# A change to a kernel

A Trainium2 kernel in Tile for eight cores. Each change is traced through the code before it is run; then its result is given, and at the end why.

## The inputs

From the reference program:

~~~python
D_MODEL = 1024
BATCH = 1
SEQ = 128
DEPTH = 2
DEC_BATCH = 1
DEC_SEQ = 512
PAST_LEN = 128
GRID_W = 64
W_A = D_MODEL // 2
N_POOL_GROUPS = 4
POOL_GROUP = W_A // N_POOL_GROUPS
POOL_HALF = (1, 2, 4, 8)
N_HEADS_B = 8
HEAD_DIM_B = (D_MODEL // 2) // N_HEADS_B
W_B = N_HEADS_B * HEAD_DIM_B
WIN_H = 8
WIN_W = 16
W_C = D_MODEL // 2
W_D = D_MODEL // 2
CONV_C = 3
CONV_D = 31
N_EVEN = (DEPTH + 1) // 2
N_ODD = DEPTH // 2
IN_EVEN = 2 * W_A + 4 * W_B
IN_ODD = 4 * W_C + 3 * W_D
EPS = 1e-6
kernel_name = "hybrid_pool_natten_conv_dit_step"
_drawn_inputs = setup_float32
def setup_float32(seed: int = 0) -> dict:
    key = jax.random.key(0)
    ks = jax.random.split(key, 24)
    nrm = lambda k, s: jax.random.normal(k, s, jnp.float32)
    D = D_MODEL
    return {
        "x_prompt": nrm(ks[0], (BATCH, SEQ, D)),
        "x_sample": nrm(ks[1], (DEC_BATCH, DEC_SEQ, D)),
        "cache_k": nrm(ks[2], (DEC_BATCH, N_EVEN, N_HEADS_B, PAST_LEN, HEAD_DIM_B)),
        "cache_v": nrm(ks[3], (DEC_BATCH, N_EVEN, N_HEADS_B, PAST_LEN, HEAD_DIM_B)),
        "c": nrm(ks[4], (DEC_BATCH, D)),
        "c_ctx": nrm(ks[5], (D,)),
        "norm_g": 1.0 + 0.02 * nrm(ks[6], (DEPTH, D)),
        "w_mod": 0.5 * D ** -0.5 * nrm(ks[7], (DEPTH, D, 3 * D)),
        "b_mod": 0.02 * nrm(ks[8], (DEPTH, 3 * D)),
        "w_in_even": D ** -0.5 * nrm(ks[9], (N_EVEN, D, IN_EVEN)),
        "w_pool": POOL_GROUP ** -0.5 * nrm(ks[10], (N_EVEN, N_POOL_GROUPS, POOL_GROUP, POOL_GROUP)),
        "pool_scale": 1.0 + 0.1 * nrm(ks[11], (N_EVEN, W_A)),
        "rpb": 0.1 * nrm(ks[12], (N_EVEN, N_HEADS_B, 2 * WIN_H - 1, 2 * WIN_W - 1)),
        "w_out_even": (W_A + W_B) ** -0.5 * nrm(ks[13], (N_EVEN, W_A + W_B, D)),
        "w_in_odd": D ** -0.5 * nrm(ks[14], (N_ODD, D, IN_ODD)),
        "conv_c": CONV_C ** -0.5 * nrm(ks[15], (N_ODD, CONV_C, W_C)),
        "conv_d": CONV_D ** -0.5 * nrm(ks[16], (N_ODD, CONV_D, W_D)),
        "conv_d_b": 0.02 * nrm(ks[17], (N_ODD, W_D)),
        "ln_g": 1.0 + 0.02 * nrm(ks[18], (N_ODD, W_D)),
        "ln_b": 0.02 * nrm(ks[19], (N_ODD, W_D)),
        "w_out_odd": (W_C + W_D) ** -0.5 * nrm(ks[20], (N_ODD, W_C + W_D, D)),
        "final_g": 1.0 + 0.02 * nrm(ks[21], (D,)),
    }
def setup_float32(seed=0):
    import zlib
    import numpy as np
    out = dict(_drawn_inputs(seed))
    spreads = {}
    factors = {'cache_k': 6.021,
     'cache_v': 5.076,
     'norm_g': 2.86,
     'pool_scale': 3.759,
     'rpb': 64.0,
     'conv_d_b': 26.039,
     'ln_g': 64.0,
     'ln_b': 64.0,
     'final_g': 7.36}
    for name, (base, spread) in spreads.items():
        noise = np.random.default_rng([zlib.crc32(name.encode()), seed]).standard_normal(out[name].shape)
        drawn = base * np.exp(spread * noise) if base else spread * noise
        out[name] = __import__('jax').numpy.asarray(drawn.astype(out[name].dtype))
    for name, factor in factors.items():
        out[name] = (out[name] * factor).astype(out[name].dtype)
    return out
def setup_inputs():
    return {k: jnp.asarray(v).astype(jnp.bfloat16) for k, v in setup_float32(0).items()}
~~~

## The kernel

This version passes the check below. Parts that the changes do not touch are left out, as marked.

~~~python
from contextlib import ExitStack
import numpy as np
import ml_dtypes
import concourse.bass as bass
from concourse import mybir
from concourse.libnrt import PhysicalAddress, logical_to_physical_core_id
from concourse.replica_groups import get_dma_mask_from_physical
BF = mybir.dt.bfloat16
F32 = mybir.dt.float32
ACT = mybir.ActivationFunctionType
OP = mybir.AluOpType
NEG = -1.0e30
EPS = 1e-6
def input_shard_spec():
    ax = ("core_a", "core_b", "hbm")
    return {
        "w_mod": (None, None, ax),
        "b_mod": (None, ax),
        "rpb": (None, ax, None, None),
        "cache_k": (None, None, ax, None, None),
        "cache_v": (None, None, ax, None, None),
        "pool_scale": (None, ax),
    }
# ... lines 24 to 31 left out
    ident = np.eye(128)
# ... lines 33 to 72 left out
def kernel(tc, ins, outs):
    nc = tc.nc
    out_p, out_s, out_k, out_v = outs
    V, S, G, T = nc.vector, nc.scalar, nc.gpsimd, nc.tensor
    groups = [list(range(8))]
    c_shared = nc.inline_tensor(_shared_consts(), name="c_shared")
    c_pool = nc.inline_tensor(_pool_consts(), name="c_pool")
    c_core = nc.inline_tensor(_core_consts(), name="c_core")
    rpb_pad = nc.dram_tensor("rpb_pad", (768,), BF)
    early = {"vec", "vecm", "wmod0", "wmod1", "xr", "we", "rpt", "braw", "kc_r", "vc", "wpl", "psc", "pm", "cdr", "th", "sil",
             "silT", "vcol", "mine0", "junk0", "junk1", "dg", "hT", "ss", "rs", "kT", "qT", "uv", "vx", "hsc", "sg", "tg", "kcT", "bm",
             "att", "pT", "abP", "send", "vec2"} | {f"P{b}" for b in range(5)} | {f"PT{b}" for b in range(5)}
    late = {"x1", "woo", "xg", "sq", "rsr", "rsp", "rsd", "rsbb", "h1", "hc", "s5", "tb", "act", "cs", "cx", "tgc", "sgc", "bg", "tgd", "sgd",
            "z", "zq", "st4", "lnd", "lnb", "zc", "zl", "tz", "dz", "x2", "x1c", "zw", "sq2", "fr", "fr2", "ya0", "ya1", "ya2", "ya3"}
    with ExitStack() as ctx:
        sb = ctx.enter_context(tc.sbuf_pool(name="sb", bufs=1))
        pp = ctx.enter_context(tc.psum_pool(name="ps", bufs=1))
        se = tc.sbuf_pool(name="se", bufs=1)
        pools = {"early": se.__enter__()}
        def st(shape, dt=BF, name=None, tag=None):
            if name in early:
                p = pools["early"]
            elif name in late:
                if "late" not in pools:
                    se.__exit__(None, None, None)
                    pools["late"] = ctx.enter_context(tc.sbuf_pool(name="sl", bufs=1, reuse_waits="tile"))
                p = pools["late"]
            else:
                p = sb
            return p.tile(shape, dt, name=name, tag=tag or name)
        def bank(name, dt=F32, tag=None):
            return pp.tile([128, 512 if dt == F32 else 1024], dt, name=name, tag=tag or name)
        pid = nc.sync.partition_id()
        ctx.enter_context(tc.manual_schedule())
        def after(inst, dep):
            tc.add_manual_dep(inst.ins, dep.ins.name, mybir.DependencyInfo(mybir.DependencyClass.Sync, mybir.DependencyReason.DATA), reason="dma order")
            return inst
# ... lines 110 to 118 left out
        ident, flip = cst[:, 0:128], cst[:, 128:256]
# ... lines 120 to 132 left out
        kc_r = st([128, 64], name="kc_r")
# ... lines 134 to 137 left out
        every1 = st([128, 8, 6], F32, name="every1")
# ... lines 139 to 144 left out
        hsc = st([128, 1], F32, name="hsc")
# ... lines 146 to 150 left out
        vx = st([128, 4, 64], name="vx")
        P = [st([128, 384], name=f"P{b}") for b in range(5)]
# ... lines 153 to 161 left out
        S.activation(out=th[:], in_=vec[0:16, :], func=ACT.Tanh, scale=0.5)
        V.tensor_scalar(out=th[:], in0=th[:], scalar1=1.0, scalar2=0.5, op0=OP.add, op1=OP.mult)
        sil = st([16, 128], name="sil")
        V.tensor_mul(out=sil[:], in0=th[:], in1=vec[0:16, :])
        pst = bank("pst", BF, tag="b0")
        T.transpose(out=pst[:, 0:16], in_=sil[:], identity=ident[0:16, 0:16])
        silT = st([128, 2, 8], name="silT")
        V.tensor_copy(out=silT[:].rearrange("p a b -> p (a b)"), in_=pst[:, 0:16])
        pst2 = bank("pst2", BF, tag="b1")
        T.transpose(out=pst2[:, 0:22], in_=vecm[:], identity=ident[0:22, 0:22])
        vcol = st([128, 22], F32, name="vcol")
        V.tensor_copy(out=vcol[:], in_=pst2[:, 0:22])
# ... lines 174 to 176 left out
        T.transpose(out=pcd[:, 0:124], in_=cdr[:], identity=ident[0:124, 0:124])
        cw = st([128, 4, 31], F32, name="cw")
        V.tensor_scalar(out=cw[:], in0=pcd[:, 0:124].rearrange("p (t k) -> p k t", k=4), scalar1=0.5, scalar2=None, op0=OP.mult)
# ... lines 180 to 191 left out
        V.tensor_copy(out=cwb[:], in_=cw[:])
        dd_ops = [(j, t) for j in range(4) for t in range(0, 31, 4)][:30]
        def dd(n):
            for j, t in dd_ops[:n]:
                diags_pool(j, t, min(t + 4, 31))
            del dd_ops[:n]
        def open_collective(outs_, n=1):
            cm = tc.collective(replica_groups=groups, shared_outs=outs_, sems=n)
            return cm, cm.__enter__()
        def modulation(l, tag, every, cm, c):
            pm_ = bank(f"pmod{l}", tag=tag)
            for j in range(3):
                for k in range(8):
                    T.matmul(pm_[:, 2 * j:2 * j + 2], lhsT=wmod[l][:, k, 128 * j:128 * j + 128], rhs=silT[:, :, k], start=(k == 0), stop=(k == 7))
            mine = st([128, 3, 2], F32, name=f"mine{l}")
            V.tensor_tensor(out=mine[:], in0=pm_[:, 0:6].rearrange("p (j c) -> p j c", c=2), in1=bmod[:, l, :].unsqueeze(2).to_broadcast([128, 3, 2]), op=OP.add)
            (recv,) = c.sems
            inc = c.remote_dma_broadcast_einops(every[:], mine[:].rearrange("p j c -> p (j c)"), remote_sem=recv, repeat="R p f -> S p R f")
            c.wait_inc(recv, inc, acquire=[every[:]])
            cm.__exit__(None, None, None)
            return c.last_trigger
        def mod_tables(l, every):
            ev = every[:].rearrange("p r f -> p (r f)").rearrange("p (k c) -> p k c", c=2)
            Gt = st([128, 8, 2], F32, name=f"G{l}")
            V.scalar_tensor_tensor(out=Gt[:], in0=ev[:, 8:16, :], scalar=1.0, in1=ng[:, l, :].unsqueeze(2).to_broadcast([128, 8, 2]), op0=OP.add, op1=OP.mult)
            return ev[:, 0:8, :], Gt, ev[:, 16:24, :]
        wcount = [0]
        def warm(tag, n):
            wcount[0] += 1
            w_ = bank(f"warm{wcount[0]}", tag=tag)
            for _ in range(n):
                T.matmul(w_[:, :], lhsT=ident, rhs=cst[:, 256:768], start=True, stop=True)
        junk = [st([128, 1024], name=f"junk{m}") for m in range(2)]
        hT = st([128, 8, 640], name="hT")
        ss = st([128, 5], F32, name="ss")
        rs = st([128, 5], F32, name="rs")
        dg = st([128, 5, 2, 128], name="dg")
        def sq_act(i):
            S.activation(out=junk[0][:], in_=xr[:, i, :], func=ACT.Square, accum_out=ss[:, i:i + 1])
        def sq_dve(i):
            V.scalar_tensor_tensor(out=junk[1][:], in0=xr[:, i, :], scalar=1.0, in1=xr[:, i, :], op0=OP.mult, op1=OP.mult, accum_out=ss[:, i:i + 1])
# ... lines 233 to 238 left out
        def normT(out, i, k):
            for m in range(2):
                T.matmul(out, lhsT=xr[:, i, 128 * k:128 * k + 128], rhs=dg[:, i, m, :], start=(m == 0), stop=(m == 1))
# ... lines 242 to 254 left out
        dgs(2)
        def evac(n, out, in_, sc, bi):
            if n % 2 == 0:
                V.tensor_scalar(out=out, in0=in_, scalar1=sc, scalar2=bi, op0=OP.mult, op1=OP.add)
            else:
                S.activation(out=out, in_=in_, func=ACT.Identity, scale=sc, bias=bi)
        wm_ = bank("warm0", tag="b6")
        for _ in range(8):
            T.matmul(wm_[:, 0:256], lhsT=ident, rhs=cst[:, 0:256], start=True, stop=True)
        ptp = [bank("ptp0", tag="b4"), bank("ptp1", tag="b5")]
        for k in range(8):
            normT(ptp[k // 4][:, 128 * (k % 4):128 * (k % 4) + 128], 4, k)
        pts = {}
        def transposes(ks, tags):
            for k, t in zip(ks, tags):
                pts[k] = bank(f"pts{k}", tag=t)
            for i in range(4):
                for k in ks:
                    normT(pts[k][:, 128 * i:128 * i + 128], i, k)
        for k, t in enumerate(("b0", "b1", "b2", "b3", "b6")):
            pts[k] = bank(f"pts{k}", tag=t)
        def rows(i):
# ... lines 277 to 285 left out
        we = st([128, 8, 448], name="we")
# ... lines 287 to 289 left out
        after(nc.sync.dma_start(out=we[:, :, 192:256], in_=wie[:, :, bass.ds(pid * 64 + 1536, 64)]), trig0)
# ... lines 291 to 302 left out
        cc = st([128, 562], name="cc")
# ... lines 304 to 313 left out
        bulk = []
        HOLD = 5
        def bulk_load(out, in_):
            i = nc.sync.dma_start(out=out, in_=in_)
            if len(bulk) < HOLD:
                if len(bulk) >= 2:
                    after(i, bulk[-2])
            elif len(bulk) >= HOLD + 3:
                after(i, bulk[-3])
            bulk.append(i)
        woe = st([128, 8, 1024], name="woe", tag="woe")
        for k in range(0, 8, 4):
            for q in range(2):
                bulk_load(woe[64 * q:64 * q + 64, k:k + 4, :], ins["w_out_even"][0, 512 * q + 64 * k:512 * q + 64 * k + 256].rearrange("(k p) f -> p k f", p=64))
        wio = st([128, 8, 3584], name="wio")
        wio_v = ins["w_in_odd"][0].rearrange("(k p) f -> p k f", p=128)
        blocks = {"bd": 2560, "ad": 2048, "gd": 3072, "gc": 1536, "cc": 512, "xc": 1024, "bc": 0}
        for o in blocks.values():
            for k in range(0, 8, 4):
                bulk_load(wio[:, k:k + 4, o:o + 512], wio_v[:, k:k + 4, o:o + 512])
        sh0, G0, gate0 = mod_tables(0, every0)
        for k in range(8):
            evac(k, hT[:, k, 512:640], ptp[k // 4][:, 128 * (k % 4):128 * (k % 4) + 128], G0[:, k, 1:2], sh0[:, k, 1:2])
        transposes((5,), ("misc",))
        transposes((6,), ("b4",))
        transposes((7,), ("b5",))
        for k in range(8):
            evac(k, hT[:, k, 0:512], pts[k][:, :], G0[:, k, 0:1], sh0[:, k, 0:1])
        kT = st([64, 640], name="kT")
        qT = st([64, 640], name="qT")
        kcT = st([64, 128], name="kcT")
        bm = st([128, 640], name="bm")
        mk = cst[:, 256:896]
        def bslice(o, j0, j1):
            n = (j1 - j0) * 8
            V.tensor_tensor(out=bm[:, o:o + n].rearrange("p (j r) -> p j r", r=8), in0=braw[:, :, j0:j1].rearrange("p r j -> p j r"), in1=mk[:, o:o + n].rearrange("p (j r) -> p j r", r=8), op=OP.add)
        pq = bank("pq", tag="b0")
        pq2 = bank("pq2", tag="b1")
        for k in range(8):
            T.matmul(pq2[:, 0:128], lhsT=we[:, k, 192:320], rhs=hT[:, k, 512:640], start=(k == 0), stop=(k == 7))
            T.matmul(pq[:, :], lhsT=we[:, k, 192:320], rhs=hT[:, k, 0:512], start=(k == 0), stop=(k == 7))
        bslice(0, 8, 32)
        bslice(192, 8, 32)
        S.activation(out=kT[:, 512:640], in_=pq2[0:64, 0:128], func=ACT.Copy)
        V.tensor_scalar(out=qT[:, 512:640], in0=pq2[64:128, 0:128], scalar1=0.125, scalar2=None, op0=OP.mult)
        S.activation(out=kT[:, 0:512], in_=pq[0:64, :], func=ACT.Copy)
        V.tensor_scalar(out=qT[:, 0:512], in0=pq[64:128, :], scalar1=0.125, scalar2=None, op0=OP.mult)
        uv = st([128, 5, 256], name="uv")
        def uv_rows(i, tag):
            n = 256 if i == 4 else 192
            pu = bank(f"pu{i}", tag=tag)
            for k in range(8):
                T.matmul(pu[:, 0:n], lhsT=hT[:, k, 128 * i:128 * i + 128], rhs=we[:, k, 0:n], start=(k == 0), stop=(k == 7))
            S.activation(out=uv[:, i, 0:n], in_=pu[:, 0:n], func=ACT.Copy)
        att = st([128, 5, 4], F32, name="att")
        PT = [st([128, 384], name=f"PT{b}") for b in range(5)]
        pab = [None, None]
        ps_, pt_ = {}, {}
        def scores(b, tag):
            ps = ps_[b] = bank(f"psS{b}", tag=tag)
            q = qT[:, 128 * b:128 * b + 128]
            if b == 4:
                T.matmul(ps[:, 0:128], lhsT=q, rhs=kT[:, 512:640], start=True, stop=True)
                return
            T.matmul(ps[:, 0:128], lhsT=q, rhs=kcT[:], start=True, stop=True)
            if b == 0:
                pieces, bo = ((128, 0, 192),), 0
            elif b == 3:
                pieces, bo = ((128, 384, 512), (256, 320, 384)), 448
            else:
                pieces, bo = ((128, 128 * b, 128 * b + 192), (320, 128 * b - 64, 128 * b)), 192
            w = 320 if b in (0, 3) else 384
            T.matmul(ps[:, 128:w], lhsT=flip, rhs=bm[:, bo:bo + w - 128], start=False, stop=False, skip_group_check=True)
            for m, (po, k0, k1) in enumerate(pieces):
                T.matmul(ps[:, po:po + k1 - k0], lhsT=q, rhs=kT[:, k0:k1], start=False, stop=(m == len(pieces) - 1), skip_group_check=True)
        def softmax(b):
            w = {4: 128, 0: 320, 3: 320}.get(b, 384)
            ps, a = ps_[b], att[:, b]
            V.tensor_reduce(out=a[:, 0:1], in_=ps[:, 0:w], axis=mybir.AxisListType.X, op=OP.max, negate=True)
            S.activation(out=P[b][:, 0:w], in_=ps[:, 0:w], func=ACT.Exp, bias=a[:, 0:1], accum_out=a[:, 1:2])
        def softnorm(b):
            w = {4: 128, 0: 320, 3: 320}.get(b, 384)
            a = att[:, b]
            V.reciprocal(out=a[:, 2:3], in_=a[:, 1:2])
            V.tensor_scalar(out=P[b][:, 0:w], in0=P[b][:, 0:w], scalar1=a[:, 2:3], scalar2=None, op0=OP.mult)
        def ptrans(b, tag):
            pt = bank(f"pt{b}", BF, tag=tag)
            n = 1 if b == 4 else 3
            for m in range(n):
                T.transpose(out=pt[:, 128 * m:128 * m + 128], in_=P[b][:, 128 * m:128 * m + 128], identity=ident)
            V.tensor_copy(out=PT[b][:, 0:128 * n], in_=pt[:, 0:128 * n])
        def pv(b):
            if b == 4:
                T.matmul(pab[1][64:128, 0:128], lhsT=uv[:, 4, 128:192], rhs=PT[4][:, 0:128], start=True, stop=True)
                return
            o = pab[0][64:128, 128 * b:128 * b + 128]
            T.matmul(o, lhsT=vc[:], rhs=PT[b][:, 0:128], start=True, stop=False)
            T.matmul(o, lhsT=uv[:, b, 128:192], rhs=PT[b][:, 128:256], start=False, stop=False)
            T.matmul(o, lhsT=vx[:, b, :], rhs=PT[b][:, 256:384], start=False, stop=True)
        sg = st([128, 640], name="sg")
        tg = st([128, 640], name="tg")
        pg_ = {}
        def gates(o, n, tag):
            pg = bank(f"pg{o}", tag=tag)
            for k in range(8):
                T.matmul(pg[:, 0:n], lhsT=we[:, k, 320:448], rhs=hT[:, k, o:o + n], start=(k == 0), stop=(k == 7))
            S.activation(out=tg[:, o:o + n], in_=pg[:, 0:n], func=ACT.Tanh, scale=0.5)
            pg_[o] = pg
        def gates_fin(o, n):
            V.tensor_scalar(out=tg[:, o:o + n], in0=tg[:, o:o + n], scalar1=1.0, scalar2=hsc[:, 0:1], op0=OP.add, op1=OP.mult)
            V.tensor_tensor(out=sg[:, o:o + n], in0=tg[:, o:o + n], in1=pg_[o][:, 0:n], op=OP.mult)
        pT = st([128, 640], name="pT")
        def pool(o, n, tag):
            pl = bank(f"pl{o}", tag=tag)
            if o == 0:
                for i in range(4):
                    T.matmul(pl[:, 0:512], lhsT=uv[:, i, 0:128], rhs=pm[:, 512 * i:512 * i + 512], start=(i == 0), stop=(i == 3))
            else:
                T.matmul(pl[:, 0:128], lhsT=uv[:, 4, 0:128], rhs=pm[:, 2048:2176], start=True, stop=True)
            S.activation(out=pT[:, o:o + n], in_=pl[:, 0:n], func=ACT.Copy)
        def pool_out(o, n):
            T.matmul(pab[0 if o == 0 else 1][0:64, 0:n], lhsT=wpl[:], rhs=pT[:, o:o + n], start=True, stop=True)
        def vx_fill(*copies):
            for (d, b, s_, i) in copies:
                G.tensor_copy(out=vx[d:d + 64, b, :], in_=uv[s_:s_ + 64, i, 128:192])
        pkc = bank("pkc", BF, tag="b2")
        T.transpose(out=pkc[0:64, 0:128], in_=kc_r[:], identity=ident)
        V.tensor_copy(out=kcT[:], in_=pkc[0:64, 0:128])
        bslice(384, 0, 8)
        bslice(448, 8, 24)
        bslice(576, 0, 8)
        uv_rows(4, "b4")
        scores(4, "b3")
        softmax(4)
        scores(0, "b2")
        softmax(0)
        uv_rows(0, "b5")
        softnorm(4)
        scores(1, "b3")
        softmax(1)
        softnorm(0)
        V.tensor_scalar(out=hsc[0:64, :], in0=psc[:], scalar1=0.5, scalar2=None, op0=OP.mult)
        gates(0, 512, "b6")
        scores(2, "b2")
        ptrans(4, "b0")
        softmax(2)
        ptrans(0, "b1")
        softnorm(1)
        uv_rows(1, "b4")
        scores(3, "b3")
        gates_fin(0, 512)
        softmax(3)
        softnorm(2)
        uv_rows(2, "b5")
        pab[0] = bank("pab_s", tag="misc")
        pab[1] = bank("pab_p", tag="b6")
        ptrans(1, "b0")
        pv(4)
        softnorm(3)
        vx_fill((0, 0, 0, 1), (64, 1, 64, 0))
        uv_rows(3, "b4")
        pv(0)
        ptrans(2, "b1")
        trig1 = modulation(1, "b5", every1, *open_collective([every1[:]]))
        vx_fill((0, 1, 0, 2), (64, 2, 64, 1), (0, 3, 64, 2))
        vx_fill((0, 2, 0, 3))
        gates(512, 128, "b2")
        ptrans(3, "b0")
        pv(1)
        pool(512, 128, "b4")
        pv(2)
        pool(0, 512, "b3")
        sh1, G1, gate1 = mod_tables(1, every1)
        gates_fin(512, 128)
        pv(2)
        pool_out(512, 128)
        V.tensor_tensor(out=abP[:, 15:143], in0=sg[:, 512:640], in1=pab[1][:, 0:128], op=OP.mult)
        a = abP[:, 0:46]
        V.tensor_copy(out=send[:, :, 0:46], in_=bass.AP(tensor=a.tensor, offset=a.offset, ap=[list(a.ap[0]), [16, 8], [1, 46]]))
        pv(3)
        pool_out(0, 512)
        gb0 = st([128, 8, 140], name="gb0")
        gb1 = st([128, 8, 80], name="gb1")
        Gb = st([128, 8, 140], name="Gb")
        Sb = st([128, 8, 140], name="Sb")
        aT = st([128, 8, 140], name="aT")
        cmA, cA = open_collective([aT[:]])
        vm = cc[:, 422:562]
        SEG = ((0, 46, 1, 0, 16), (46, 94, 0, 16, 64))
        for (o, n, q, o2, n2) in SEG:
            G.tensor_copy(out=gb0[:, :, o:o + n], in_=gate0[:, :, q:q + 1].to_broadcast([128, 8, n]))
        for (o, n, q, o2, n2) in SEG:
            vmb = vm[:, o:o + n].unsqueeze(1).to_broadcast([128, 8, n])
            G.tensor_tensor(out=Gb[:, :, o:o + n], in0=G1[:, :, q:q + 1].to_broadcast([128, 8, n]), in1=vmb, op=OP.mult)
            G.tensor_tensor(out=Sb[:, :, o:o + n], in0=sh1[:, :, q:q + 1].to_broadcast([128, 8, n]), in1=vmb, op=OP.mult)
        dd(3)
        V.tensor_tensor(out=send[:, :, 61:125].rearrange("p r c -> p c r"), in0=sg[:, 0:512].rearrange("p (c r) -> p c r", r=8), in1=pab[0][:, :].rearrange("p (c r) -> p c r", r=8), op=OP.mult)
        V.tensor_copy(out=send[:, 0:7, 125:140], in_=send[:, 1:8, 61:76])
        V.tensor_copy(out=send[:, 1:8, 46:61], in_=send[:, 0:7, 110:125])
        (recv,) = cA.sems
        inc = cA.remote_dma_broadcast_einops(aT[:], send[:], remote_sem=recv, rearrange="R p S f -> S p R f")
        cA.wait_inc(recv, inc, acquire=[aT[:]])
        cmA.__exit__(None, None, None)
        after(bulk[HOLD], cA.last_trigger)
        kv_all = st([128, 8, 128], name="kv_all")
        with tc.collective(replica_groups=groups, shared_outs=[kv_all[:]], sems=1) as c:
            (recv,) = c.sems
            inc = c.remote_dma_broadcast_einops(kv_all[:], uv[:, 4, 128:256], remote_sem=recv, repeat="R p f -> S p R f")
            c.wait_inc(recv, inc, acquire=[kv_all[:]])
        xo = st([128, 8, 140], name="xo")
        CG = ((0, 3), (3, 6), (6, 8))
        for g, (c0, c1) in enumerate(CG):
            px = bank(f"px{g}", tag=("b2", "b3", "b0")[g])
            for c_ in range(c0, c1):
                o = (c_ - c0) * 140
                T.matmul(px[:, o:o + 46], lhsT=xr[:, 4, 128 * c_:128 * c_ + 128], rhs=cc[:, 376:422], start=True, stop=True)
                for i in range(4):
                    T.matmul(px[:, o + 46:o + 140], lhsT=xr[:, i, 128 * c_:128 * c_ + 128], rhs=cc[:, 94 * i:94 * i + 94], start=(i == 0), stop=(i == 3))
            S.activation(out=xo[:, c0:c1, :].rearrange("p c t -> p (c t)"), in_=px[:, 0:140 * (c1 - c0)], func=ACT.Copy)
        dd(4)
        dC = st([128, 12, 128], name="dC")
        dF = st([128, 8, 128], name="dF")
        pcv = bank("pcv", BF, tag="b4")
        T.transpose(out=pcv[:, 0:32], in_=vec2[:], identity=ident[0:32, 0:32])
        v2 = st([128, 32], F32, name="v2")
        V.tensor_copy(out=v2[:], in_=pcv[:, 0:32])
        v2b = st([128, 12], F32, name="v2b")
        V.tensor_scalar(out=v2b[:], in0=v2[:, 0:12], scalar1=0.5, scalar2=None, op0=OP.mult)
        warm("b2", 6)
        x1 = st([128, 8, 140], name="x1")
        woo = st([128, 8, 1024], name="woo")
        woo_v = ins["w_out_odd"][0].rearrange("(k p) f -> p k f", p=128)
        for k in range(0, 8, 2):
            bulk_load(woo[:, k:k + 2, :], woo_v[:, k:k + 2, :])
        nc.sync.dma_start(out=out_v[0, 0].rearrange("h t d -> t h d"), in_=kv_all[:, :, 0:64])
        nc.sync.dma_start(out=out_k[0, 0].rearrange("h t d -> t h d"), in_=kv_all[:, :, 64:128])
        ya = [st([80, 8, 256], name=f"ya{q}") for q in range(4)]
        def ya_init(q):
            S.activation(out=ya[q][:, 1:8, :], in_=woe[0:80, 0:7, 0:256], func=ACT.Copy)
        ya_init(0)
        ya_init(1)
        xg = st([128, 8, 140], name="xg")
        sq = st([128, 8, 140], name="sq")
        pss = bank("pss", tag="misc")
        YG = ((0, 2), (2, 4), (4, 6), (6, 7), (7, 8))
        def stats(c0, c1):
            for c_ in range(c0, c1):
                for m in range(2):
                    T.matmul(pss[0:70, m:m + 1], lhsT=sq[:, c_, 70 * m:70 * m + 70], rhs=ones[:, 0:1], start=(c_ == 0 and m == 0), stop=(c_ == 7), skip_group_check=True)
        for g, (c0, c1) in enumerate(YG):
            py = bank(f"py{g}", tag=("b4", "b5", "b6", "b3", "b0")[g])
            n = 140 * (c1 - c0)
            for c_ in range(c0, c1):
                o = (c_ - c0) * 140
                for k in range(8):
                    T.matmul(py[:, o:o + 140], lhsT=woe[:, k, 128 * c_:128 * c_ + 128], rhs=aT[:, k, :], start=(k == 0), stop=(k == 7))
            fl = lambda t: t[:, c0:c1, :].rearrange("p c t -> p (c t)")
            V.tensor_tensor(out=fl(x1), in0=fl(gb0), in1=py[:, 0:n], op=OP.mult)
            V.tensor_tensor(out=fl(x1), in0=fl(x1), in1=fl(xo), op=OP.add)
            S.activation(out=fl(sq), in_=fl(x1), func=ACT.Square)
            if g > 1:
                stats(*YG[g - 2])
        warm("b2", 2)
        stats(*YG[3])
        stats(*YG[4])
        warm("b2", 4)
        ya_init(2)
        ya_init(3)
        rsr = st([70, 2], F32, name="rsr")
        rsp = st([70, 2], F32, name="rsp")
        rsd = st([70, 2, 70], name="rsd")
        V.tensor_scalar(out=rsr[:], in0=pss[0:70, 0:2], scalar1=1.0 / 1024, scalar2=EPS, op0=OP.mult, op1=OP.add)
        for c0, c1 in ((0, 2), (2, 6), (6, 8)):
            fl = lambda t: t[:, c0:c1, :].rearrange("p c t -> p (c t)")
            V.tensor_tensor(out=fl(xg), in0=fl(x1), in1=fl(Gb), op=OP.mult)
        G.tensor_tensor(out=rsp[:], in0=rsr[:], in1=mhalf[0:70, :].to_broadcast([70, 2]), op=OP.pow)
        prs = bank("prs", tag="b1")
        for m in range(2):
            V.tensor_scalar(out=rsd[:, m, :], in0=ident[0:70, 0:70], scalar1=rsp[:, m:m + 1], scalar2=None, op0=OP.mult)
            T.matmul(prs[:, 70 * m:70 * m + 70], lhsT=ones[0:70, :], rhs=rsd[:, m, :], start=True, stop=True)
        rsbb = st([128, 140], name="rsbb")
        V.tensor_copy(out=rsbb[:], in_=prs[:, 0:140])
        h1 = st([128, 8, 140], name="h1")
        hc = st([128, 8, 84], name="hc")
        warm("b2", 5)
        for E, c0, c1 in ((G, 6, 8), (V, 0, 2), (V, 2, 4), (V, 4, 6)):
            E.tensor_tensor(out=xg[:, c0:c1, :], in0=xg[:, c0:c1, :], in1=rsbb[:].unsqueeze(1).to_broadcast([128, c1 - c0, 140]), op=OP.mult)
            E.tensor_tensor(out=h1[:, c0:c1, :], in0=xg[:, c0:c1, :], in1=Sb[:, c0:c1, :], op=OP.add)
        V.tensor_copy(out=hc[:, :, 0:18], in_=h1[:, :, 14:32])
        V.tensor_copy(out=hc[:, :, 18:84], in_=h1[:, :, 60:126])
        for (o, n, q, o2, n2) in SEG:
            G.tensor_copy(out=gb1[:, :, o2:o2 + n2], in_=gate1[:, :, q:q + 1].to_broadcast([128, 8, n2]))
        dd(5)
        x1c = st([128, 8, 80], name="x1c")
        G.tensor_copy(out=x1c[:, :, 0:16], in_=x1[:, :, 15:31])
        G.tensor_copy(out=x1c[:, :, 16:80], in_=x1[:, :, 61:125])
        def proj(name, j, src, n, out):
            o = blocks[name] + 128 * j
            for k in range(8):
                T.matmul(out, lhsT=wio[:, k, o:o + 128], rhs=src[:, k, :], start=(k == 0), stop=(k == 7))
        def proj4(name, tag):
            p_ = bank("p" + name, tag=tag)
            for j in range(4):
                proj(name, j, hc, 84, p_[:, 84 * j:84 * j + 84])
            return p_
        s5 = st([128, 4, 5, 46], name="s5")
        tb = st([128, 4, 140], name="tb")
        for h in range(2):
            pb = bank(f"pbd{h}", tag="b0" if h else "b2")
            pa = bank(f"pad{h}", tag="b1" if h else "b3")
            for j in range(2):
                proj("bd", 2 * h + j, h1, 140, pb[:, 140 * j:140 * j + 140])
            S.activation(out=tb[:, 2 * h:2 * h + 2, :].rearrange("p c t -> p (c t)"), in_=pb[:, 0:280], func=ACT.Tanh, scale=0.5)
            for j in range(2):
                proj("ad", 2 * h + j, h1, 140, pa[:, 140 * j:140 * j + 140])
            pav = pa[:, 0:280].rearrange("p (c t) -> p c t", t=140)
            V.scalar_tensor_tensor(out=s5[:, 2 * h:2 * h + 2, 0, :], in0=tb[:, 2 * h:2 * h + 2, 0:46], scalar=1.0, in1=pav[:, :, 0:46], op0=OP.add, op1=OP.mult)
            for j in range(2):
# ... lines 632 to 635 left out
                V.scalar_tensor_tensor(out=s5[:, ch, 1:5, :], in0=win(tb[:, ch, :], 46), scalar=1.0, in1=win(pa, 140 * j + 46), op0=OP.add, op1=OP.mult)
        cmF, cF = open_collective([y[:] for y in ya], 4)
        act = st([128, 8, 80], name="act")
        diags(S, 3, 24, 31)
# ... lines 640 to 658 left out
        S.activation(out=tgd[:], in_=pgd[:, 0:336], func=ACT.Tanh, scale=0.5)
        st4 = st([80, 8], F32, name="st4")
        lnd = st([80, 2, 80], name="lnd")
        V.tensor_scalar(out=st4[:, 0:2], in0=pmv[0:80, 0:2], scalar1=1.0 / 512, scalar2=None, op0=OP.mult)
        V.tensor_mul(out=st4[:, 2:3], in0=st4[:, 0:1], in1=st4[:, 0:1])
        V.tensor_tensor(out=st4[:, 3:4], in0=st4[:, 1:2], in1=st4[:, 2:3], op=OP.subtract)
        V.tensor_scalar(out=st4[:, 3:4], in0=st4[:, 3:4], scalar1=0.0, scalar2=EPS, op0=OP.max, op1=OP.add)
        G.tensor_tensor(out=st4[:, 4:5], in0=st4[:, 3:4], in1=mhalf[0:80, :], op=OP.pow)
        V.tensor_scalar(out=tgd[:], in0=tgd[:], scalar1=1.0, scalar2=0.25, op0=OP.add, op1=OP.mult)
        sgd = st([128, 4, 84], name="sgd")
        V.tensor_tensor(out=sgd[:].rearrange("p c t -> p (c t)"), in0=tgd[:], in1=pgd[:, 0:336], op=OP.mult)
        pgc = proj4("gc", "b6")
        V.tensor_scalar(out=lnd[:, 0, :], in0=ident[0:80, 0:80], scalar1=st4[:, 4:5], scalar2=None, op0=OP.mult)
        V.tensor_scalar(out=lnd[:, 1, :], in0=lnd[:, 0, :], scalar1=st4[:, 0:1], scalar2=None, op0=OP.mult)
        tgc = st([128, 336], name="tgc")
        S.activation(out=tgc[:], in_=pgc[:, 0:336], func=ACT.Tanh, scale=0.5)
        cs = st([128, 4, 84], name="cs")
        pc = proj4("cc", "b4")
        S.activation(out=cs[:].rearrange("p c t -> p (c t)"), in_=pc[:, 0:336], func=ACT.Copy)
        pln = bank("pln", tag="b2")
        T.matmul(pln[:, 0:160], lhsT=ones[0:80, :], rhs=lnd[:].rearrange("p a t -> p (a t)"), start=True, stop=True)
        lnb = st([128, 2, 80], name="lnb")
        V.tensor_copy(out=lnb[:].rearrange("p a t -> p (a t)"), in_=pln[:, 0:160])
        px_ = proj4("xc", "b5")
        zc = st([128, 4, 80], name="zc")
        V.tensor_tensor(out=zc[:], in0=z[:], in1=lnb[:, 0:1, :].to_broadcast([128, 4, 80]), op=OP.mult)
        V.tensor_tensor(out=zc[:], in0=zc[:], in1=lnb[:, 1:2, :].to_broadcast([128, 4, 80]), op=OP.subtract)
        zl = st([128, 4, 80], name="zl")
        for j in range(4):
            if j % 2:
                S.activation(out=zl[:, j, :], in_=zc[:, j, :], func=ACT.Identity, scale=v2[:, 16 + j:17 + j], bias=v2[:, 20 + j:21 + j])
            else:
                V.tensor_scalar(out=zl[:, j, :], in0=zc[:, j, :], scalar1=v2[:, 16 + j:17 + j], scalar2=v2[:, 20 + j:21 + j], op0=OP.mult, op1=OP.add)
        tz = st([128, 4, 80], name="tz")
        S.activation(out=tz[:].rearrange("p c t -> p (c t)"), in_=zl[:].rearrange("p c t -> p (c t)"), func=ACT.Tanh, scale=0.5)
        sgc = st([128, 336], name="sgc")
        V.scalar_tensor_tensor(out=sgc[:], in0=tgc[:], scalar=1.0, in1=pgc[:, 0:336], op0=OP.add, op1=OP.mult)
        cx = st([128, 4, 84], name="cx")
        V.tensor_tensor(out=cx[:].rearrange("p c t -> p (c t)"), in0=cs[:].rearrange("p c t -> p (c t)"), in1=px_[:, 0:336], op=OP.mult)
        zw = st([128, 4, 80], name="zw")
        V.tensor_tensor(out=zw[:, :, 0:16], in0=zl[:, :, 0:16], in1=sgd[:, :, 1:17], op=OP.mult)
        V.tensor_tensor(out=zw[:, :, 16:80], in0=zl[:, :, 16:80], in1=sgd[:, :, 19:83], op=OP.mult)
        V.scalar_tensor_tensor(out=act[:, 4:8, :].rearrange("p c t -> p (c t)"), in0=tz[:].rearrange("p c t -> p (c t)"), scalar=1.0, in1=zw[:].rearrange("p c t -> p (c t)"), op0=OP.add, op1=OP.mult)
# ... lines 702 to 708 left out
        V.tensor_tensor(out=bg[:].rearrange("p c t -> p (c t)"), in0=sgc[:], in1=pbc[:, 0:336], op=OP.mult)
        pccv = pcc[:, 0:320].rearrange("p (c t) -> p c t", t=80)
        V.tensor_tensor(out=act[:, 0:4, 0:16], in0=bg[:, :, 1:17], in1=pccv[:, :, 0:16], op=OP.mult)
        V.tensor_tensor(out=act[:, 0:4, 16:80], in0=bg[:, :, 19:83], in1=pccv[:, :, 16:80], op=OP.mult)
        for m in range(8):
            S.activation(out=dF[:, m, :], in_=ident, func=ACT.Copy, scale=v2[:, 24 + m:25 + m])
        x2 = st([128, 8, 80], name="x2")
        sq2 = st([128, 8, 80], name="sq2")
        p2 = [bank("p20", tag="b0"), bank("p21", tag="b3")]
        pf = [bank("pf0", tag="b6"), bank("pf1", tag="b4")]
        pfs = bank("pfs", tag="misc")
        def out_proj(h, k0, k1):
            for d in range(4 * h, 4 * h + 4):
                for k in range(k0, k1):
                    T.matmul(p2[h][:, 80 * (d % 4):80 * (d % 4) + 80], lhsT=woo[:, k, 128 * d:128 * d + 128], rhs=act[:, k, :], start=(k == 4 and d % 4 == 0), stop=(k == 3), skip_group_check=True)
        out_proj(0, 4, 8)
        out_proj(1, 4, 8)
        out_proj(0, 0, 4)
        out_proj(1, 0, 4)
        for n_, (d0, d1) in enumerate(((0, 4), (4, 7), (7, 8))):
            h = d0 // 4
            hs = slice(d0, d1)
            o = 80 * (d0 % 4)
            w_ = 80 * (d1 - d0)
            fl = lambda t: t[:, hs, :].rearrange("p c t -> p (c t)")
            V.tensor_tensor(out=fl(x2), in0=fl(gb1), in1=p2[h][:, o:o + w_], op=OP.mult)
            V.tensor_tensor(out=fl(x2), in0=fl(x2), in1=fl(x1c), op=OP.add)
            S.activation(out=fl(sq2), in_=fl(x2), func=ACT.Square)
            for d in range(d0, d1):
                T.matmul(pf[h][0:80, 128 * (d % 4):128 * (d % 4) + 128], lhsT=x2[:, d, :], rhs=dF[:, d, :], start=True, stop=True)
            for d in range(d0, d1):
                T.matmul(pfs[0:80, 0:1], lhsT=sq2[:, d, :], rhs=ones[:, 0:1], start=(d == 0), stop=(d == 7))
        fr = st([80, 1], F32, name="fr")
        V.tensor_scalar(out=fr[:], in0=pfs[0:80, 0:1], scalar1=1.0 / 1024, scalar2=EPS, op0=OP.mult, op1=OP.add)
        fr2 = st([80, 1], F32, name="fr2")
        G.tensor_tensor(out=fr2[:], in0=fr[:], in1=mhalf[0:80, :], op=OP.pow)
        for q in range(4):
            src = pf[q // 2][0:80, 256 * (q % 2):256 * (q % 2) + 256]
            if q % 2 == 0:
                V.tensor_scalar(out=ya[q][:, 0, :], in0=src, scalar1=fr2[:, 0:1], scalar2=None, op0=OP.mult)
            else:
                S.activation(out=ya[q][:, 0, :], in_=src, func=ACT.Copy, scale=fr2[:, 0:1])
        for arm in tc.SwitchCoreId([mybir.EngineType.Pool], n=128):
            r = arm.logical % 8
            phys = lambda c_: logical_to_physical_core_id(arm.logical - r + c_, arm.node_id_4)
            to = PhysicalAddress.from_phys(phys(0), node_id=arm.node_id_4)
            if r:
                for q in range(4):
                    cF.remote_dma(ya[q][:, r, :], ya[q][:, 0, :], remote_sem=cF.sems[q], pid=to.pnc, routing_id=to.rid, dma_engine_mask=get_dma_mask_from_physical(phys(r), phys(0)))
            else:
                cF.wait_entry_barrier(synchronizes=[y[:, 1:8, :] for y in ya])
                for q in range(4):
                    cF.wait_inc(cF.sems[q], sum(get_dma_mask_from_physical(phys(c_), phys(0)).bit_count() for c_ in range(1, 8)), acquire=[ya[q][:, 1:8, :]])
        cmF.__exit__(None, None, None)
        for q in range(4):
            cols = slice(256 * q, 256 * q + 256)
            nc.sync.dma_start(out=out_s[0].rearrange("(r t) d -> t r d", r=8)[:, :, cols], in_=ya[q][16:80, :, :])
            nc.scalar.dma_start(out=out_p[0].rearrange("(r t) d -> t r d", r=8)[:, :, cols], in_=ya[q][0:16, :, :])
~~~

## The check

Each version is built for the chip and then run in the instruction-level simulator with its race detector on. The run must end, and the outputs must be finite and agree with the reference within bounds. A version can fail by a data race, a semaphore race, a deadlock, NaN or inf, wrong values, a read of memory that it has not written, or a refusal by the build. The simulator fills memory that was never written with NaN and refuses most reads of bytes that still belong to an earlier tile. Tile gives a tile its slot at its first write; tiles of one tag take their slots in the order in which the code first writes them, while other ready work may be reordered; a deadlock over slots is found when the kernel is built. The race detector takes semaphore waits and drains, with what follows from them, as order. Queue order serves between TensorE's matmuls and transposes, except in the row-tile case below; on another engine it does not order a compute instruction's write after an earlier compute instruction's read, whatever the distance. It also counts as data races, when nothing orders them, two engines on one PSUM bank and 32-partition quadrant, reads included; two matmuls from different row tiles of one tiling mode into one bank and quadrant; and two Pool instructions in which different Q7 cores both read or both write the same 16 partitions, the cores being counted from each operand's start partition. A wait on an engine's compute instruction covers its earlier compute instructions. Most reads of SBUF or PSUM bytes last written under another tensor's name are refused, padding included.

## Change 1, to the kernel above

~~~diff
--- before.py
+++ after.py
@@ -80,7 +80,7 @@
     c_core = nc.inline_tensor(_core_consts(), name="c_core")
     rpb_pad = nc.dram_tensor("rpb_pad", (768,), BF)
     early = {"vec", "vecm", "wmod0", "wmod1", "xr", "we", "rpt", "braw", "kc_r", "vc", "wpl", "psc", "pm", "cdr", "th", "sil",
-             "silT", "vcol", "mine0", "junk0", "junk1", "dg", "hT", "ss", "rs", "kT", "qT", "uv", "vx", "hsc", "sg", "tg", "kcT", "bm",
+             "silT", "mine0", "junk0", "junk1", "dg", "hT", "ss", "rs", "kT", "qT", "vx", "hsc", "sg", "tg", "kcT", "bm",
              "att", "pT", "abP", "send", "vec2"} | {f"P{b}" for b in range(5)} | {f"PT{b}" for b in range(5)}
     late = {"x1", "woo", "xg", "sq", "rsr", "rsp", "rsd", "rsbb", "h1", "hc", "s5", "tb", "act", "cs", "cx", "tgc", "sgc", "bg", "tgd", "sgd",
             "z", "zq", "st4", "lnd", "lnb", "zc", "zl", "tz", "dz", "x2", "x1c", "zw", "sq2", "fr", "fr2", "ya0", "ya1", "ya2", "ya3"}
@@ -261,6 +261,10 @@
         wm_ = bank("warm0", tag="b6")
         for _ in range(8):
             T.matmul(wm_[:, 0:256], lhsT=ident, rhs=cst[:, 0:256], start=True, stop=True)
+        kcT = st([64, 128], name="kcT")
+        pkc = bank("pkc", BF, tag="misc")
+        T.transpose(out=pkc[0:64, 0:128], in_=kc_r[:], identity=ident)
+        V.tensor_copy(out=kcT[:], in_=pkc[0:64, 0:128])
         ptp = [bank("ptp0", tag="b4"), bank("ptp1", tag="b5")]
         for k in range(8):
             normT(ptp[k // 4][:, 128 * (k % 4):128 * (k % 4) + 128], 4, k)
@@ -332,8 +336,8 @@
             for k in range(0, 8, 4):
                 bulk_load(wio[:, k:k + 4, o:o + 512], wio_v[:, k:k + 4, o:o + 512])
         sh0, G0, gate0 = mod_tables(0, every0)
-        for k in range(8):
-            evac(k, hT[:, k, 512:640], ptp[k // 4][:, 128 * (k % 4):128 * (k % 4) + 128], G0[:, k, 1:2], sh0[:, k, 1:2])
+        for k in (0, 4, 1, 5, 2, 6, 3, 7):
+            evac(k // 4, hT[:, k, 512:640], ptp[k // 4][:, 128 * (k % 4):128 * (k % 4) + 128], G0[:, k, 1:2], sh0[:, k, 1:2])
         transposes((5,), ("misc",))
         transposes((6,), ("b4",))
         transposes((7,), ("b5",))
@@ -341,23 +345,31 @@
             evac(k, hT[:, k, 0:512], pts[k][:, :], G0[:, k, 0:1], sh0[:, k, 0:1])
         kT = st([64, 640], name="kT")
         qT = st([64, 640], name="qT")
-        kcT = st([64, 128], name="kcT")
         bm = st([128, 640], name="bm")
         mk = cst[:, 256:896]
         def bslice(o, j0, j1):
             n = (j1 - j0) * 8
             V.tensor_tensor(out=bm[:, o:o + n].rearrange("p (j r) -> p j r", r=8), in0=braw[:, :, j0:j1].rearrange("p r j -> p j r"), in1=mk[:, o:o + n].rearrange("p (j r) -> p j r", r=8), op=OP.add)
-        pq = bank("pq", tag="b0")
-        pq2 = bank("pq2", tag="b1")
+        pq = [bank("pqa", tag="b0"), bank("pqb", tag="b1")]
+        pq2 = bank("pq2", tag="b3")
         for k in range(8):
-            T.matmul(pq2[:, 0:128], lhsT=we[:, k, 192:320], rhs=hT[:, k, 512:640], start=(k == 0), stop=(k == 7))
-            T.matmul(pq[:, :], lhsT=we[:, k, 192:320], rhs=hT[:, k, 0:512], start=(k == 0), stop=(k == 7))
+            w_ = we[:, k, 192:320]
+            T.matmul(pq2[:, 0:128], lhsT=w_, rhs=hT[:, k, 512:640], start=(k == 0), stop=(k == 7))
+            T.matmul(pq[0][:, 0:256], lhsT=w_, rhs=hT[:, k, 0:256], start=(k == 0), stop=(k == 7))
+            T.matmul(pq[1][:, 0:256], lhsT=w_, rhs=hT[:, k, 256:512], start=(k == 0), stop=(k == 7))
         bslice(0, 8, 32)
         bslice(192, 8, 32)
-        S.activation(out=kT[:, 512:640], in_=pq2[0:64, 0:128], func=ACT.Copy)
-        V.tensor_scalar(out=qT[:, 512:640], in0=pq2[64:128, 0:128], scalar1=0.125, scalar2=None, op0=OP.mult)
-        S.activation(out=kT[:, 0:512], in_=pq[0:64, :], func=ACT.Copy)
-        V.tensor_scalar(out=qT[:, 0:512], in0=pq[64:128, :], scalar1=0.125, scalar2=None, op0=OP.mult)
+        bslice(384, 0, 8)
+        def k_evac(o, n, p):
+            S.activation(out=kT[:, o:o + n], in_=p[0:64, 0:n], func=ACT.Copy)
+        def q_evac(o, n, p):
+            V.tensor_scalar(out=qT[:, o:o + n], in0=p[64:128, 0:n], scalar1=0.125, scalar2=None, op0=OP.mult)
+        k_evac(512, 128, pq2)
+        q_evac(0, 256, pq[0])
+        k_evac(256, 256, pq[1])
+        q_evac(512, 128, pq2)
+        k_evac(0, 256, pq[0])
+        q_evac(256, 256, pq[1])
         uv = st([128, 5, 256], name="uv")
         def uv_rows(i, tag):
             n = 256 if i == 4 else 192
@@ -436,12 +448,6 @@
         def vx_fill(*copies):
             for (d, b, s_, i) in copies:
                 G.tensor_copy(out=vx[d:d + 64, b, :], in_=uv[s_:s_ + 64, i, 128:192])
-        pkc = bank("pkc", BF, tag="b2")
-        T.transpose(out=pkc[0:64, 0:128], in_=kc_r[:], identity=ident)
-        V.tensor_copy(out=kcT[:], in_=pkc[0:64, 0:128])
-        bslice(384, 0, 8)
-        bslice(448, 8, 24)
-        bslice(576, 0, 8)
         uv_rows(4, "b4")
         scores(4, "b3")
         softmax(4)
@@ -452,6 +458,8 @@
         scores(1, "b3")
         softmax(1)
         softnorm(0)
+        bslice(448, 8, 24)
+        bslice(576, 0, 8)
         V.tensor_scalar(out=hsc[0:64, :], in0=psc[:], scalar1=0.5, scalar2=None, op0=OP.mult)
         gates(0, 512, "b6")
         scores(2, "b2")
@@ -474,7 +482,7 @@
         uv_rows(3, "b4")
         pv(0)
         ptrans(2, "b1")
-        trig1 = modulation(1, "b5", every1, *open_collective([every1[:]]))
+        pool(0, 512, "b3")
         vx_fill((0, 1, 0, 2), (64, 2, 64, 1), (0, 3, 64, 2))
         vx_fill((0, 2, 0, 3))
         gates(512, 128, "b2")
@@ -482,10 +490,7 @@
         pv(1)
         pool(512, 128, "b4")
         pv(2)
-        pool(0, 512, "b3")
-        sh1, G1, gate1 = mod_tables(1, every1)
         gates_fin(512, 128)
-        pv(2)
         pool_out(512, 128)
         V.tensor_tensor(out=abP[:, 15:143], in0=sg[:, 512:640], in1=pab[1][:, 0:128], op=OP.mult)
         a = abP[:, 0:46]
@@ -496,16 +501,12 @@
         gb1 = st([128, 8, 80], name="gb1")
         Gb = st([128, 8, 140], name="Gb")
         Sb = st([128, 8, 140], name="Sb")
-        aT = st([128, 8, 140], name="aT")
-        cmA, cA = open_collective([aT[:]])
         vm = cc[:, 422:562]
         SEG = ((0, 46, 1, 0, 16), (46, 94, 0, 16, 64))
         for (o, n, q, o2, n2) in SEG:
             G.tensor_copy(out=gb0[:, :, o:o + n], in_=gate0[:, :, q:q + 1].to_broadcast([128, 8, n]))
-        for (o, n, q, o2, n2) in SEG:
-            vmb = vm[:, o:o + n].unsqueeze(1).to_broadcast([128, 8, n])
-            G.tensor_tensor(out=Gb[:, :, o:o + n], in0=G1[:, :, q:q + 1].to_broadcast([128, 8, n]), in1=vmb, op=OP.mult)
-            G.tensor_tensor(out=Sb[:, :, o:o + n], in0=sh1[:, :, q:q + 1].to_broadcast([128, 8, n]), in1=vmb, op=OP.mult)
+        aT = st([128, 8, 140], name="aT")
+        cmA, cA = open_collective([aT[:]])
         dd(3)
         V.tensor_tensor(out=send[:, :, 61:125].rearrange("p r c -> p c r"), in0=sg[:, 0:512].rearrange("p (c r) -> p c r", r=8), in1=pab[0][:, :].rearrange("p (c r) -> p c r", r=8), op=OP.mult)
         V.tensor_copy(out=send[:, 0:7, 125:140], in_=send[:, 1:8, 61:76])
@@ -515,11 +516,8 @@
         cA.wait_inc(recv, inc, acquire=[aT[:]])
         cmA.__exit__(None, None, None)
         after(bulk[HOLD], cA.last_trigger)
-        kv_all = st([128, 8, 128], name="kv_all")
-        with tc.collective(replica_groups=groups, shared_outs=[kv_all[:]], sems=1) as c:
-            (recv,) = c.sems
-            inc = c.remote_dma_broadcast_einops(kv_all[:], uv[:, 4, 128:256], remote_sem=recv, repeat="R p f -> S p R f")
-            c.wait_inc(recv, inc, acquire=[kv_all[:]])
+        modulation(1, "b5", every1, *open_collective([every1[:]]))
+        dd(3)
         xo = st([128, 8, 140], name="xo")
         CG = ((0, 3), (3, 6), (6, 8))
         for g, (c0, c1) in enumerate(CG):
@@ -530,7 +528,6 @@
                 for i in range(4):
                     T.matmul(px[:, o + 46:o + 140], lhsT=xr[:, i, 128 * c_:128 * c_ + 128], rhs=cc[:, 94 * i:94 * i + 94], start=(i == 0), stop=(i == 3))
             S.activation(out=xo[:, c0:c1, :].rearrange("p c t -> p (c t)"), in_=px[:, 0:140 * (c1 - c0)], func=ACT.Copy)
-        dd(4)
         dC = st([128, 12, 128], name="dC")
         dF = st([128, 8, 128], name="dF")
         pcv = bank("pcv", BF, tag="b4")
@@ -545,8 +542,6 @@
         woo_v = ins["w_out_odd"][0].rearrange("(k p) f -> p k f", p=128)
         for k in range(0, 8, 2):
             bulk_load(woo[:, k:k + 2, :], woo_v[:, k:k + 2, :])
-        nc.sync.dma_start(out=out_v[0, 0].rearrange("h t d -> t h d"), in_=kv_all[:, :, 0:64])
-        nc.sync.dma_start(out=out_k[0, 0].rearrange("h t d -> t h d"), in_=kv_all[:, :, 64:128])
         ya = [st([80, 8, 256], name=f"ya{q}") for q in range(4)]
         def ya_init(q):
             S.activation(out=ya[q][:, 1:8, :], in_=woe[0:80, 0:7, 0:256], func=ACT.Copy)
@@ -573,6 +568,15 @@
             S.activation(out=fl(sq), in_=fl(x1), func=ACT.Square)
             if g > 1:
                 stats(*YG[g - 2])
+            if g == 0:
+                sh1, G1, gate1 = mod_tables(1, every1)
+                for (o, n, q, o2, n2) in SEG:
+                    vmb = vm[:, o:o + n].unsqueeze(1).to_broadcast([128, 8, n])
+                    G.tensor_tensor(out=Sb[:, :, o:o + n], in0=sh1[:, :, q:q + 1].to_broadcast([128, 8, n]), in1=vmb, op=OP.mult)
+            if g == 1:
+                for (o, n, q, o2, n2) in SEG:
+                    vmb = vm[:, o:o + n].unsqueeze(1).to_broadcast([128, 8, n])
+                    V.tensor_tensor(out=Gb[:, :, o:o + n], in0=G1[:, :, q:q + 1].to_broadcast([128, 8, n]), in1=vmb, op=OP.mult)
         warm("b2", 2)
         stats(*YG[3])
         stats(*YG[4])
@@ -603,10 +607,17 @@
         V.tensor_copy(out=hc[:, :, 18:84], in_=h1[:, :, 60:126])
         for (o, n, q, o2, n2) in SEG:
             G.tensor_copy(out=gb1[:, :, o2:o2 + n2], in_=gate1[:, :, q:q + 1].to_broadcast([128, 8, n2]))
-        dd(5)
+        dd(6)
         x1c = st([128, 8, 80], name="x1c")
         G.tensor_copy(out=x1c[:, :, 0:16], in_=x1[:, :, 15:31])
         G.tensor_copy(out=x1c[:, :, 16:80], in_=x1[:, :, 61:125])
+        kv_all = st([128, 8, 128], name="kv_all")
+        with tc.collective(replica_groups=groups, shared_outs=[kv_all[:]], sems=1) as c:
+            (recv,) = c.sems
+            inc = c.remote_dma_broadcast_einops(kv_all[:], uv[:, 4, 128:256], remote_sem=recv, repeat="R p f -> S p R f")
+            c.wait_inc(recv, inc, acquire=[kv_all[:]])
+        nc.sync.dma_start(out=out_v[0, 0].rearrange("h t d -> t h d"), in_=kv_all[:, :, 0:64])
+        nc.sync.dma_start(out=out_k[0, 0].rearrange("h t d -> t h d"), in_=kv_all[:, :, 64:128])
         def proj(name, j, src, n, out):
             o = blocks[name] + 128 * j
             for k in range(8):
@@ -618,11 +629,15 @@
             return p_
         s5 = st([128, 4, 5, 46], name="s5")
         tb = st([128, 4, 140], name="tb")
+        pbs = [bank("pbd0", tag="b2"), bank("pbd1", tag="b0")]
+        for ks in ((0, 1), (2, 3), (4, 5), (6, 7)):
+            for j in range(4):
+                for k in ks:
+                    o = blocks["bd"] + 128 * j
+                    T.matmul(pbs[j // 2][:, 140 * (j % 2):140 * (j % 2) + 140], lhsT=wio[:, k, o:o + 128], rhs=h1[:, k, :], start=(k == 0 and j % 2 == 0), stop=(k == 7), skip_group_check=True)
         for h in range(2):
-            pb = bank(f"pbd{h}", tag="b0" if h else "b2")
             pa = bank(f"pad{h}", tag="b1" if h else "b3")
-            for j in range(2):
-                proj("bd", 2 * h + j, h1, 140, pb[:, 140 * j:140 * j + 140])
+            pb = pbs[h]
             S.activation(out=tb[:, 2 * h:2 * h + 2, :].rearrange("p c t -> p (c t)"), in_=pb[:, 0:280], func=ACT.Tanh, scale=0.5)
             for j in range(2):
                 proj("ad", 2 * h + j, h1, 140, pa[:, 140 * j:140 * j + 140])
@@ -673,12 +688,16 @@
         tgc = st([128, 336], name="tgc")
         S.activation(out=tgc[:], in_=pgc[:, 0:336], func=ACT.Tanh, scale=0.5)
         cs = st([128, 4, 84], name="cs")
-        pc = proj4("cc", "b4")
-        S.activation(out=cs[:].rearrange("p c t -> p (c t)"), in_=pc[:, 0:336], func=ACT.Copy)
+        pc = bank("pcc_", tag="b4")
+        for j in range(2):
+            proj("cc", j, hc, 84, pc[:, 84 * j:84 * j + 84])
         pln = bank("pln", tag="b2")
         T.matmul(pln[:, 0:160], lhsT=ones[0:80, :], rhs=lnd[:].rearrange("p a t -> p (a t)"), start=True, stop=True)
         lnb = st([128, 2, 80], name="lnb")
         V.tensor_copy(out=lnb[:].rearrange("p a t -> p (a t)"), in_=pln[:, 0:160])
+        for j in range(2, 4):
+            proj("cc", j, hc, 84, pc[:, 84 * j:84 * j + 84])
+        S.activation(out=cs[:].rearrange("p c t -> p (c t)"), in_=pc[:, 0:336], func=ACT.Copy)
         px_ = proj4("xc", "b5")
         zc = st([128, 4, 80], name="zc")
         V.tensor_tensor(out=zc[:], in0=z[:], in1=lnb[:, 0:1, :].to_broadcast([128, 4, 80]), op=OP.mult)
@@ -721,10 +740,9 @@
             for d in range(4 * h, 4 * h + 4):
                 for k in range(k0, k1):
                     T.matmul(p2[h][:, 80 * (d % 4):80 * (d % 4) + 80], lhsT=woo[:, k, 128 * d:128 * d + 128], rhs=act[:, k, :], start=(k == 4 and d % 4 == 0), stop=(k == 3), skip_group_check=True)
-        out_proj(0, 4, 8)
-        out_proj(1, 4, 8)
-        out_proj(0, 0, 4)
-        out_proj(1, 0, 4)
+        for h in range(2):
+            out_proj(h, 4, 8)
+            out_proj(h, 0, 4)
         for n_, (d0, d1) in enumerate(((0, 4), (4, 7), (7, 8))):
             h = d0 // 4
             hs = slice(d0, d1)
@@ -742,9 +760,10 @@
         V.tensor_scalar(out=fr[:], in0=pfs[0:80, 0:1], scalar1=1.0 / 1024, scalar2=EPS, op0=OP.mult, op1=OP.add)
         fr2 = st([80, 1], F32, name="fr2")
         G.tensor_tensor(out=fr2[:], in0=fr[:], in1=mhalf[0:80, :], op=OP.pow)
-        for q in range(4):
+        QS = (0, 2, 1, 3)
+        for q in QS:
             src = pf[q // 2][0:80, 256 * (q % 2):256 * (q % 2) + 256]
-            if q % 2 == 0:
+            if q < 2:
                 V.tensor_scalar(out=ya[q][:, 0, :], in0=src, scalar1=fr2[:, 0:1], scalar2=None, op0=OP.mult)
             else:
                 S.activation(out=ya[q][:, 0, :], in_=src, func=ACT.Copy, scale=fr2[:, 0:1])
@@ -753,14 +772,14 @@
             phys = lambda c_: logical_to_physical_core_id(arm.logical - r + c_, arm.node_id_4)
             to = PhysicalAddress.from_phys(phys(0), node_id=arm.node_id_4)
             if r:
-                for q in range(4):
+                for q in QS:
                     cF.remote_dma(ya[q][:, r, :], ya[q][:, 0, :], remote_sem=cF.sems[q], pid=to.pnc, routing_id=to.rid, dma_engine_mask=get_dma_mask_from_physical(phys(r), phys(0)))
             else:
                 cF.wait_entry_barrier(synchronizes=[y[:, 1:8, :] for y in ya])
-                for q in range(4):
+                for q in QS:
                     cF.wait_inc(cF.sems[q], sum(get_dma_mask_from_physical(phys(c_), phys(0)).bit_count() for c_ in range(1, 8)), acquire=[ya[q][:, 1:8, :]])
         cmF.__exit__(None, None, None)
-        for q in range(4):
+        for q in QS:
             cols = slice(256 * q, 256 * q + 256)
             nc.sync.dma_start(out=out_s[0].rearrange("(r t) d -> t r d", r=8)[:, :, cols], in_=ya[q][16:80, :, :])
             nc.scalar.dma_start(out=out_p[0].rearrange("(r t) d -> t r d", r=8)[:, :, cols], in_=ya[q][0:16, :, :])
~~~

### Trace

1. The diff, in order.
   - `early` drops `vcol` and `uv`, so both tiles go to `sb`.
   - `kcT`/`pkc` move ahead of `ptp`, and the bank goes from b2 to misc.
   - The `hT[:, k, 512:640]` evacuation is reordered, with the engine chosen by `k // 4`.
   - `pq` becomes two banks (b0, b1), and `pq2` moves to b3. The K/Q evacuations are split.
   - `bslice(384…)` moves earlier, `bslice(448…)` and `bslice(576…)` later.
   - `modulation(1)` moves behind the `aT` collective. `pool(0,512)` moves earlier, and a second `pv(2)` goes.
   - `cmA, cA = open_collective([aT[:]])` moves behind the `gb0` copies. `Gb`/`Sb` move into the YG loop.
   - The `kv_all` collective and its two stores move behind `x1c`.
   - `dd` counts go from 3,4,5 to 3,3,6.
   - `pbd0`/`pbd1` interleave over k. `cc` is split around `pln`.
   - `out_proj` is reordered, and the final loops run in `QS` order.

2. Pools. `uv[:, 4, 128:256]` is now read by the kv collective after `x1` has closed `se`. With `uv` in `sb` those bytes are never handed to a late tile, so the read stays under its own name. The move adds 2560 + 96 bytes to `sb` and takes as many from `early`. The full total cannot be formed from the printed lines.

3. `kcT`. Does `pkc` in misc block anything? Its reader, the `V.tensor_copy`, follows at once, and `pts5` takes misc later. The load of `kc_r` lies in left-out lines, so it is not guessed at. `scores` reads `kcT` long after.

4. K/Q split. `pts0`, `pts1` and `pts3` held b0, b1 and b3, and their evacuations precede the new matmuls in code without needing them. For k=0 the three matmuls start three different banks; k=7 stops them. `k_evac` reads partitions 0:64 and `q_evac` 64:128, which are different quadrants. `qT` gets 0:256, 256:512 and 512:640, and `kT` the same, so every column is written.

5. Bias slices. `scores(0)` reads `bm` 0:192. `scores(1)` and `scores(2)` read 192:448, made of 192:384 and the early 384:448. `scores(3)` reads 448:640, written by 448:576 and 576:640 after `softmax(1)`, ahead of `scores(3)`. All are written before they are read.

6. The evacuation order (0,4,1,5,…) puts k<4 (`ptp0`) on VectorE and k≥4 (`ptp1`) on ScalarE. Two banks, no conflict.

7. `pool(0,512,"b3")` needs `uv` rows 0–3; `uv_rows(3)` precedes it, and b3's `psS3` was read by `softmax(3)`. One `pv(2)` remains, with `start=True` on its first matmul, so its sum is complete.

8. `modulation(1)`: `wmod[1]` and `silT` are early tiles, and the matmuls come before `x1` opens the late pool. b5 last held `pu2`, already evacuated. `mod_tables(1)` runs at g=0, and the inner loop's `o`, `n`, `q` overwrite only names that are recomputed. `gate1` is used later by `gb1`. The printed lines use `trig1` nowhere else.

9. `pbs`: for ks=(0,1), j=0 k=0 starts the bank; j=1 k=0 has `start=False` and finds its columns' bits clear, so it overwrites. The PSUM page of the Trainium skill states this behaviour for disjoint columns under one `first_mm`. In the middle trip ks=(4,5) everything accumulates; k=7 stops. `out_proj` per h likewise starts only at k=4, d%4=0.

10. `cc` around `pln`: banks b4 and b2 are separate, and each j is a whole group. The `cs` read follows all four. The closing loops give `pf[0]` to VectorE and `pf[1]` to ScalarE. Sender and receiver use the same semaphore index q, so order alone changes.

11. The Pool queue around the moved collective. `vx_fill` contains `(64, 2, 64, 1)`, that is `G.tensor_copy(out=vx[64:128, 2, :], in_=uv[64:128, 1, 128:192])`. Counted from the operand's start partition, core 0 takes partitions 64–79, core 1 80–95, up to core 3 at 112–127. `(0, 3, 64, 2)` also reads 64–79 with core 0. Among themselves the copies agree: partitions 64–79 always belong to core 0, and 0–15 to core 0.

12. The next Pool instructions are now `G.tensor_copy(out=gb0[:, :, o:o + n], in_=gate0[…])` on 128 partitions from 0, where core 4 reads and writes 64–79. Different cores thus read, and different cores write, the same 16 partitions. Does something order them? Formerly `open_collective([aT[:]])` stood between; now it stands behind the copies, and `modulation(1)` has left too. The `gb0` copies read `every0`, whose arrival long precedes `vx_fill`, and write a fresh `sb` tile. Neither operand depends on the `vx_fill` copies or on an instruction that waited for them. The GPSIMD page of the Trainium skill says that consecutive Pool instructions are no barrier between the Q7 cores and that a semaphore wait is needed where one reads partitions that a different core wrote in the one before.

13. Is the earlier side different? The `vx_fill` copies wait on ScalarE's `uv` evacuations, downstream of TensorE and the collective for `every0`, so Pool work feeding that chain is covered. No similar wait stands between the last `vx_fill` copies and `gb0`. The consumers of `vx` are TensorE matmuls in `pv`, and nothing from them returns to Pool before `gb0`. What the open emits on Pool is not printed, but its removal from this gap leaves no printed wait there.

14. `kv_all` and `dd`: 3+3+6 equals 3+4+5, so the same twelve diagonal blocks are issued by that point. The kv wait precedes both stores on the sync queue, under `acquire=[kv_all[:]]`.

15. Weighing. The PSUM groups, late reads and final exchange close on printed lines. The Pool pair `vx_fill` then `gb0` does not: different Q7 cores use partitions 64–127 with no printed wait between, on every schedule. A data race is the forecast, with doubt over what the builder adds on the Pool queue.

Verdict before the run: it fails with a data race (chance of passing: 41 in 100).

### Result

The version passed the check.

## Why change 1 passed

A near version deadlocked:

~~~text
concourse.bass_interp.DeadlockException: Deadlock detected!
Core 0, ins I-763, BassTilePoolBoundary (release boundary of pool se) from kernel.py::97 deadlocked waiting for instruction I-945, InstRemoteDMABroadcastHostgenTriggerAnt from kernel.py::616 to complete in instruction I-763
Core 0, ins I-763, BassTilePoolBoundary (release boundary of pool se) from kernel.py::97 deadlocked waiting for instruction I-2153, BassTileRelease from test.py::544 to start in instruction I-763
[cut]
~~~

From that version to this one:

~~~diff
--- before.py
+++ after.py
@@ -81,5 +81,5 @@
     rpb_pad = nc.dram_tensor("rpb_pad", (768,), BF)
     early = {"vec", "vecm", "wmod0", "wmod1", "xr", "we", "rpt", "braw", "kc_r", "vc", "wpl", "psc", "pm", "cdr", "th", "sil",
-             "silT", "mine0", "junk0", "junk1", "dg", "hT", "ss", "rs", "kT", "qT", "uv", "vx", "hsc", "sg", "tg", "kcT", "bm",
+             "silT", "mine0", "junk0", "junk1", "dg", "hT", "ss", "rs", "kT", "qT", "vx", "hsc", "sg", "tg", "kcT", "bm",
              "att", "pT", "abP", "send", "vec2"} | {f"P{b}" for b in range(5)} | {f"PT{b}" for b in range(5)}
     late = {"x1", "woo", "xg", "sq", "rsr", "rsp", "rsd", "rsbb", "h1", "hc", "s5", "tb", "act", "cs", "cx", "tgc", "sgc", "bg", "tgd", "sgd",
@@ -516,5 +516,6 @@
         cA.wait_inc(recv, inc, acquire=[aT[:]])
         cmA.__exit__(None, None, None)
-        after(bulk[HOLD], modulation(1, "b5", every1, *open_collective([every1[:]])))
+        after(bulk[HOLD], cA.last_trigger)
+        modulation(1, "b5", every1, *open_collective([every1[:]]))
         dd(3)
         xo = st([128, 8, 140], name="xo")
~~~

The place most easily broken is the moved `kv_all` collective. It now stands after `x1 = st(...)`, and `x1` is the first late tile, so its `st` call runs `se.__exit__(None, None, None)`. Early tiles must be finished before late tiles take their space. Yet `c.remote_dma_broadcast_einops(kv_all[:], uv[:, 4, 128:256], ...)` reads `uv` after that point.

The line that keeps it right is the edited `early` set. Without `"uv"` there, `st` places `uv` in `sb`, and the boundary of `se` need not wait for this read.

The near version kept `"uv"` in `early`. Its message says that the release boundary of pool `se` (I-763) waits for I-945, a remote broadcast trigger, and for a tile release, I-2153. The trigger comes from line 616, which by the hunk counts is the `kv_all` send in that version; the release is likely that of `uv`. The message names neither tile. The message is cut before it shows how the send in turn waits for the boundary. The code offers one path: the `x1c` copies ahead of the send read `x1`, a late tile that is first written after `se` is closed. The message shows the boundary waiting for this one accessor of an early tile; that it waits for every accessor is inferred. The lines shown name no load, so the second changed line, which moves what `bulk[HOLD]` waits for, is not what they report.

`mod_tables(1, every1)` also moved behind `x1` and reads `ng`. If `ng` is a view of `vcol`, as 16 + 6 = 22 columns suggest, dropping `"vcol"` serves the same end (likely; not run).

On a chip. No chip run of this version is shown, and a pass in the simulator leaves that open.

The trace in hindsight. Steps 12, 13 and 15 went wrong. The core count is right: for `vx_fill`'s `(64, 2, 64, 1)` core 0 takes partitions 64–79, for `gb0` core 4. But "no printed wait between" became a flat "No similar wait stands" in step 13 and "on every schedule" in step 15. The kernel is written in Tile, which generates the semaphore waits, so a missing wait in the source proves no missing wait in the program. The check counts such pairs and the run reported no race on this one, so a wait very likely orders it; the printed code does not show which.

Step 12 also errs on `modulation(1)`: it stood before the last two `vx_fill` calls, never between them and `gb0`.

Step 2 met the real point, but only as bytes not "handed to a late tile". It never asked what the boundary waits for, so the deadlock went unweighed. Step 8 passed over the late `ng` read. Step 14 speaks of a wait on the sync queue: `wait_inc` executes nothing, and the stores wait because they read `kv_all`, named in `acquire`.

To carry over. When a read moves behind the first tile of a pool that replaces another, check that the tile read is not in the closed pool, since the boundary waits for that read while the read may wait for the boundary. In a Tile kernel, do not infer an unordered Pool pair from the lack of a written wait.
